# A change to a kernel

A Trainium2 kernel in raw Bass. Each change is traced through the code before it is run; then its result is given, and at the end why.

## The inputs

From the reference program:

~~~python
D_MODEL = 1024
BATCH = 1
SEQ = 256
DEPTH = 2
EPS = 1e-6
PLE_DIM = 256
N_BRANCHES = 4
CONV_CH = 512
CONV_K = 31
SSM_HEADS = 8
SSM_HEAD_DIM = 64
SSM_INNER = SSM_HEADS * SSM_HEAD_DIM
SSM_GROUPS = 2
SSM_STATE = 64
SSM_CONV = 5
SSM_CONV_CH = SSM_INNER + 2 * SSM_GROUPS * SSM_STATE
SSM_CHUNK = 128
ATT_PATTERNS = ((128, 1), (512, 4), (2048, 16))
ATT_GROUPS = len(ATT_PATTERNS)
ATT_HEADS = 8
ATT_HEAD_DIM = 64
ATT_WIDTH = ATT_HEADS * ATT_HEAD_DIM
REL_BUCKETS = 32
REL_MAX_DIST = 1024
FNET_GROUPS = 4
FNET_GROUP_DIM = 128
FNET_WIDTH = FNET_GROUPS * FNET_GROUP_DIM
FFN_DIM = 2816
N_EXPERTS = 8
TOP_K = 2
EXPERT_DIM = 3584
ATT_IN_COLS = 3 * ATT_GROUPS * ATT_WIDTH
CONV_IN_COLS = 2 * CONV_CH
SSM_IN_COLS = SSM_INNER + SSM_CONV_CH + 2 * SSM_HEADS
FNET_IN_COLS = FNET_WIDTH
OFF_CONV = ATT_IN_COLS
OFF_SSM = OFF_CONV + CONV_IN_COLS
OFF_FNET = OFF_SSM + SSM_IN_COLS
IN_COLS = OFF_FNET + FNET_IN_COLS
kernel_name = 'hybrid_parallel_mixer_encoder'
~~~

The reference program's inputs, by name, type and shape:

~~~text
x: float32 [1, 256, 1024]
p: float32 [2, 1, 256, 256]
rel_bias: float32 [32, 24]
norm_mix: float32 [2, 1024]
w_in: float32 [2, 1024, 7440]
conv_dw: float32 [2, 31, 512]
conv_dw_b: float32 [2, 512]
conv_ln_g: float32 [2, 512]
conv_ln_b: float32 [2, 512]
conv_out: float32 [2, 512, 1024]
ssm_conv_w: float32 [2, 5, 768]
ssm_conv_b: float32 [2, 768]
ssm_a_log: float32 [2, 2, 8]
ssm_dt_bias: float32 [2, 2, 8]
ssm_d: float32 [2, 8]
ssm_norm: float32 [2, 512]
ssm_out: float32 [2, 512, 1024]
attn_out: float32 [2, 512, 1024]
fnet_out: float32 [2, 512, 1024]
w_gate: float32 [2, 4, 1024, 1024]
b_gate: float32 [2, 4, 1024]
w_out: float32 [2, 1024, 1024]
norm_ffn: float32 [2, 1024]
ffn_w1: float32 [1, 1024, 2816]
ffn_w3: float32 [1, 1024, 2816]
ffn_w2: float32 [1, 2816, 1024]
moe_router: float32 [1, 1024, 8]
moe_w1: float32 [1, 8, 1024, 3584]
moe_w3: float32 [1, 8, 1024, 3584]
moe_w2: float32 [1, 8, 3584, 1024]
ple_gate: float32 [2, 1024, 1024]
ple_proj: float32 [2, 256, 1024]
final_norm: float32 [1024]
~~~

## The kernel

This version passes the check below. Parts that the changes do not touch are left out, as marked.

~~~python
from contextlib import ExitStack
import math
import numpy as np
import concourse.bass as bass
from concourse import mybir
F32 = mybir.dt.float32
F32R = mybir.dt.float32r
I32 = mybir.dt.int32
U32 = mybir.dt.uint32
ACT = mybir.ActivationFunctionType
ALU = mybir.AluOpType
AX_X = mybir.AxisListType.X
P = 128
D_MODEL = 1024
SEQ = 256
DEPTH = 2
EPS = 1e-6
PLE_DIM = 256
N_BRANCHES = 4
CONV_CH, CONV_K = 512, 31
SSM_HEADS, SSM_HEAD_DIM, SSM_GROUPS, SSM_STATE, SSM_CONV = 8, 64, 2, 64, 5
# ... lines 22 to 24 left out
ATT_GROUPS, ATT_HEADS, ATT_HEAD_DIM = 3, 8, 64
ATT_WIDTH = ATT_HEADS * ATT_HEAD_DIM
REL_BUCKETS, REL_MAX_DIST = 32, 1024
FNET_GROUPS, FNET_GROUP_DIM = 4, 128
FNET_WIDTH = FNET_GROUPS * FNET_GROUP_DIM
FFN_DIM, N_EXPERTS, EXPERT_DIM = 2816, 8, 3584
# ... lines 31 to 35 left out
KT = D_MODEL // P
TT = SEQ // P
CT = CONV_CH // P
XT = SSM_CONV_CH // P
# ... lines 40 to 43 left out
BLK = 2048
RING = 6
COLS = BLK // KT
PROJ_BLOCKS = 29
BRANCH_BLOCKS = 6
MIX_BLOCKS = PROJ_BLOCKS + N_BRANCHES * BRANCH_BLOCKS + 4
MIX_ROUNDS = 10
DENSE_CHUNKS = FFN_DIM // COLS
EXP_CHUNKS = EXPERT_DIM // COLS
# ... lines 53 to 58 stand in the diff
DENSE_UNITS, PASS_UNITS = 6 * DENSE_CHUNKS, 6 * EXP_CHUNKS
DENSE_BLOCKS = 3 * DENSE_CHUNKS
FIRST_BLOCKS = 4
FIRST_UNITS = 4
MAX_PASSES = 2 * N_EXPERTS
# ... lines 64 to 86 left out
N_PROJ = 59
# ... lines 88 to 93 left out
HB = N_BRANCHES // 2
LATE_BLOCKS = HB * BRANCH_BLOCKS + 4
EARLY_BLOCKS = 17
BRANCH_UNITS, LATE_UNITS = 2 * BRANCH_BLOCKS, 2 * LATE_BLOCKS
# ... lines 98 to 101 left out
def trunk_program(nc, x, wm, wd, we, wp, pk_in, cst_in, onehot, relb, out):
    ctx = ExitStack()
    with ctx:
        def sb(name, shape, dt=F32):
            return ctx.enter_context(nc.sbuf_tensor(name, shape, dt))
        def sem(name):
            return ctx.enter_context(nc.semaphore(name))
        scratch = nc.dram_tensor("bias_rows", [ATT_HEADS, ATT_GROUPS, 2 * SEQ], F32)
        with nc.sbuf_tensor("ring", [P, RING, BLK], F32) as ring:
# ... lines 111 to 113 left out
        xn = sb("xn", [P, KT, SEQ])
        mix = sb("mix", [P, KT, SEQ])
        pk = sb("params_sb", [P, PK])
        cst = sb("constants_sb", [P, CK])
        gs = sb("gs", [P, 2, SEQ])
        gt = sb("gt", [P, 2, SEQ])
# ... lines 120 to 122 left out
        cnt = sb("cnt", [P, 4])
        passes_sb = sb("passes", [P, 1], I32)
# ... lines 125 to 128 left out
        def msb(name, shape, dt=F32):
            return mixers.enter_context(nc.sbuf_tensor(name, shape, dt))
# ... lines 131 to 169 left out
        xhi = sb("xhi", [P, KT, SEQ], F32R)
        whi = sb("whi", [P, SLOTS, UNIT], F32R)
        wlo = sb("wlo", [P, SLOTS, UNIT], F32R)
        xlo = sb("xlo", [P, KT, SEQ], F32R)
        hhi = sb("hhi", [P, 2, 2, SEQ], F32R)
        hlo = sb("hlo", [P, 2, 2, SEQ], F32R)
        hs, hid = gs, gt
        yx = sb("yx", [P, D_MODEL])
        gat = sb("gat", [P, TT, P])
        gatw = sb("gatw", [P, TT, P])
        sca = sb("sca", [P, SEQ])
# ... lines 181 to 190 left out
        onehot_sb = ybr_flat[0:REL_BUCKETS + 1, 0:n_oh].rearrange("p (g c) -> p g c", g=ATT_GROUPS)
        relb_sb = ybr_flat[0:REL_BUCKETS + 1, n_oh:n_oh + ATT_GROUPS * ATT_HEADS]
        rows_sb = ybr_flat[0:ATT_HEADS, 2048:2048 + n_oh].rearrange("p (g c) -> p g c", g=ATT_GROUPS)
        ps = ctx.enter_context(nc.psum_tensor("ps", [P, 8 * 512], F32))
        def bank(b, lo=0, n=512):
            return ps[:, 512 * b + lo:512 * b + lo + n]
        def par(name, i=0, n=1):
            return pk[:, AT[name] + i:AT[name] + i + n]
        def con(name, i=0, n=P):
            return cst[:, CAT[name] + i:CAT[name] + i + n]
        s_loaded = [sem(f"ring_loaded{i}") for i in range(RING)]
# ... lines 202 to 204 left out
        s_relT = sem("bias_rows_product")
        s_relL = sem("bias_inputs_loaded")
        s_relC = sem("bias_rows_copied")
        s_relW = sem("bias_rows_written")
        s_pk = sem("params_loaded")
        s_h = sem("h_with_ffn")
        s_hr = sem("h_tile_ready")
        s_sq = sem("squares_ready")
# ... lines 213 to 216 left out
        s_xn = sem("xn_ready")
        s_pj = sem("proj_tile_ready")
# ... lines 219 to 266 left out
        s_wo = sem("w_out_tile_ready")
        s_th = sem("late_unit_hi")
        s_tl = sem("late_unit_lo")
        s_eh = sem("early_unit_hi")
        s_ed = sem("early_unit_lo")
        s_eih = sem("early_input_hi")
        s_eil = sem("early_input_lo")
# ... lines 274 to 279 left out
        s_wh = sem("weight_unit_hi")
        s_wl = sem("weight_unit_lo")
        s_wu = sem("weight_unit_used")
# ... lines 283 to 299 left out
        s_st = sem("scatter_transposed")
# ... lines 301 to 306 stand in the diff
        s_out = sem("out_written")
        s_step = sem("pool_step")
        def wait_block(eng, r, j):
            eng.wait_ge(s_loaded[j % RING], (r + (j // RING + 1)) * 16)
        def load_block(eng, j, src, used=None):
# ... lines 312 to 318 left out
        def mixer_used(l, j):
            if j < PROJ_BLOCKS:
                return s_pj, l * N_PROJ + (2 * j + 2 + (1 if j >= 9 else 0))
            if j < MIX_BLOCKS - LATE_BLOCKS:
                b, k = divmod(j - PROJ_BLOCKS, BRANCH_BLOCKS)
                return s_br, l * (N_BRANCHES * KT) + (b * KT + (2, 4, 4, 6, 8, 8)[k])
            return s_tl, l * LATE_UNITS + 2 * (j - (MIX_BLOCKS - LATE_BLOCKS) + 1)
# ... lines 326 to 332 stand in the diff
            return 2 * j + 2 + (1 if j >= 9 else 0)
        def tile_w(j, half):
            return [ring[:, j % RING, k * COLS + half * P:k * COLS + half * P + P] for k in range(KT)]
        block = ctx.enter_context(nc.Block())
        @block.sync
        def _(sp):
# ... lines 339 to 341 left out
            sp.dma_start(pk[:, :], pk_in[0]).then_inc(s_pk, 16)
            def load_ple(l, used):
                for j in range(PLE_BLOCKS):
# ... lines 345 to 363 stand in the diff
                        for j in range(RING):
                            load_block(sp, j, wd[i * RING + j], split_used(i * RING + j))
                    for j in range(3):
                        load_block(sp, j, wd[DENSE_CHUNKS // 2 * RING + j], split_used(DENSE_BLOCKS - 3 + j))
# ... lines 368 to 374 stand in the diff
                        for j in range(FIRST_BLOCKS, FIRST_BLOCKS + RING):
                            load_block(sp, j, we[i * RING + j], split_used(i * RING + (n * RING + DENSE_BLOCKS + j)))
# ... lines 377 to 387 left out
                    with sp.If(n > N_EXPERTS):
                        with sp.Fori(0, N_EXPERTS * PASS_ROUNDS) as i:
                            load_round(i, N_EXPERTS * PASS_ROUNDS)
# ... lines 391 to 399 stand in the diff
                for k, (a, b) in enumerate(zip(lhs, rhs)):
                    m = pe.matmul(dst, a, b, start=k == 0, stop=k == len(lhs) - 1)
                return m
            def norm_sum(k, j):
                pe.wait_ge(s_sq, k * KT + (j + 1))
                m = pe.matmul(bank(7, 0, SEQ), con("ones"), mix[:, j, :], start=j == 0, stop=j == KT - 1,
                              skip_group_check=True)
                if j == KT - 1:
                    m.then_inc(s_ms, 1)
            def project(l):
                base = l * N_PROJ
                def room(t):
                    if t >= 4:
                        pe.wait_ge(s_pf, base + (t - 3))
                def weights(j, k, lo, n):
# ... lines 415 to 426 stand in the diff
                    for half in range(2):
# ... lines 428 to 430 left out
                def token_major(j, t):
                    for tt in range(TT):
                        room(t + tt)
# ... lines 434 to 444 stand in the diff
                room(t)
                pe.wait_ge(s_pk, l * 16 + 16)
# ... lines 447 to 455 left out
                for j in range(11, 17):
# ... lines 457 to 462 stand in the diff
                    wait_block(pe, l * LAYER0_ROUNDS, j)
# ... lines 464 to 615 left out
            def three(dst, lhs, rhs, first, last):
                pe.matmul(dst, lhs[0], rhs[0], start=first, stop=False, skip_group_check=True)
                pe.matmul(dst, lhs[0], rhs[1], start=False, stop=False, skip_group_check=True)
                return pe.matmul(dst, lhs[1], rhs[0], start=False, stop=last, skip_group_check=True)
            def both(hi, lo, *at):
                return hi[at], lo[at]
# ... lines 622 to 647 left out
            def mix_out(l):
                pe.wait_ge(s_bm, (l + 1) * (N_BRANCHES * KT) + 2)
                units = l * LATE_UNITS + HB * BRANCH_UNITS
                for m_ in range(KT):
                    if m_ >= 4:
                        pe.wait_ge(s_hr, l * (2 * KT) + (m_ - 3))
                    for u in range(2):
                        unit = m_ // 2 * 2 + u
                        pe.wait_ge(s_tl, units + (unit + 1))
                        for k in range(4 * u, 4 * u + 4):
# ... lines 658 to 664 stand in the diff
                        norm_sum(l * 2 + 1, m_ - 2)
                norm_sum(l * 2 + 1, KT - 2)
# ... lines 667 to 720 left out
            def experts(passes):
# ... lines 722 to 740 left out
                def scatter(n, m_):
                    pe.wait_ge(s_ea, n * KT + (m_ + 1))
                    pe.matmul(bank(6 + m_ % 2, 0, SEQ), yx[:, m_ * P:m_ * P + P], sca[:, :],
                              start=True, stop=True).then_inc(s_eo, 1)
# ... lines 745 to 801 left out
                done = pe.snap(passes, min_val=N_EXPERTS, max_val=MAX_PASSES)
# ... lines 803 to 839 stand in the diff
                ssm_prep(l)
                query_key_heads(l)
                ssm_out(l)
# ... lines 843 to 891 stand in the diff
                    early_highs(2 * pair + 4)
# ... lines 893 to 1005 left out
            def attention(l):
# ... lines 1007 to 1011 left out
                for j in range(2):
# ... lines 1013 to 1022 stand in the diff
            def late_first(l):
# ... lines 1024 to 1026 left out
            def branches(l):
                free_after = (2, 2, 4, 4, 4, 4, 6, 6, 8, 8, 8, 8)
                with act.Fori(HB, N_BRANCHES) as b:
                    done = l * (N_BRANCHES * KT) + b * KT
# ... lines 1031 to 1043 left out
                            highs_of(6 + (0, 2, 6)[m_ // 2], (2, 4, 2)[m_ // 2])
                act.wait_ge(s_br, (l + 1) * (N_BRANCHES * KT))
# ... lines 1046 to 1055 stand in the diff
                act.wait_ge(s_wu, units + (u + 1))
                lo = (first + u) % 2 * UNIT
                act.activation(whi[:, slot, :], ring[:, j % RING, lo:lo + UNIT], ACT.Copy).then_inc(s_wh, 1)
            def highs(units, first, n, r, j):
                for u in range(n):
                    high(units, first, u, r, j + (first % 2 + u) // 2)
            def dense():
# ... lines 1063 to 1069 stand in the diff
                        act.wait_ge(s_hm, c)
                    act.activation(hs[:, :, :], ps[:, 0:1024].rearrange("p (b t) -> p b t", b=2)[:, :, 0:SEQ],
# ... lines 1072 to 1093 left out
            def experts():
                act.wait_ge(s_rr, 1)
                n_p = act.value_load(passes_sb[0:1, 0:1], min_val=N_EXPERTS, max_val=MAX_PASSES)
                def tokens(n):
                    for j in range(2):
                        act.wait_ge(s_xg, n * 2 + (j + 1))
                        act.activation(xhi[:, 4 * j:4 * j + 4, 0:P], bank(6 + j).rearrange("p (c t) -> p c t", c=4),
                                       ACT.Copy).then_inc(s_xgc, 1)
                def sums(n):
# ... lines 1103 to 1111 stand in the diff
                    r = q * PASS_ROUNDS + r0
                    def chunk(k, cc, j, rr):
                        act.wait_ge(s_wu, u0 + (SLOTS if cc == 0 else k * 6 + (SLOTS - 2)))
                        act.wait_ge(s_hm, c0 + k)
                        act.activation(hs[:, 0, :], bank(cc % 2, 0, SEQ), ACT.Silu).then_inc(s_si, 1)
                        highs(u0 + (k * 6 + 4), 2, 2, rr, j)
                        if cc == EXP_CHUNKS - 2:
                            act.wait_ge(s_st, q + 1)
                            act.activation(sca[:, :], bank(6, 0, SEQ), ACT.Copy).then_inc(s_stc, 1)
                        act.wait_ge(s_ht, c0 + k + (1 - DENSE_CHUNKS))
                        act.activation(hhi[:, cc % 2, :, 0:P], bank(2 + cc % 2, 0, SEQ).rearrange(
                            "p (h t) -> p h t", h=2), ACT.Copy).then_inc(s_hh, 1)
                        if cc == 0:
                            sums(q)
                        for u in range(2, 6):
                            high(u0 + (k * 6 + 4), 2, u, rr, j + u // 2)
                    for k in range(4):
                        chunk(k, k, 4 + 3 * k, r)
                    with act.Fori(2, EXP_CHUNKS // 2 - 1) as i:
                        for c in range(2):
                            chunk(i * 2 + c, 4 + c, 4 + 3 * c, r + i)
                    k = EXP_CHUNKS - 2
                    chunk(k, k, 4 + 3 * k, r)
# ... lines 1135 to 1186 stand in the diff
                for u in range(2):
                    dve.wait_ge(s_eh, l * (2 * EARLY_BLOCKS) + (2 * j + u + 1))
                    cols = slice(u * UNIT, u * UNIT + UNIT)
                    dve.tensor_tensor(ring_lo[:, j % RING, cols], ring[:, j % RING, cols],
                                      whi[:, (2 * j + u) % SLOTS, :], ALU.subtract).then_inc(s_ed, 1)
            def glu_pair(l, pair):
                dve.wait_ge(s_pf, l * N_PROJ + (4 * pair + 4))
# ... lines 1194 to 1205 stand in the diff
                glu_pair(l, 0)
                early_low(l, 5)
                early_low(l, 6)
                glu_pair(l, 1)
            def conv(l, first, last):
                n = l * (CT * CONV_K)
                for op in range(first, last):
# ... lines 1213 to 1215 left out
                    col = par("conv_dw", op)
# ... lines 1217 to 1418 left out
            def attention(l):
                with dve.Fori(0, HB) as i:
# ... lines 1421 to 1430 stand in the diff
                    dve.wait_ge(s_ih, l * KT + (first + k + 1))
                    dve.tensor_tensor(xlo[:, 2 * k:2 * k + 2, :], src[:, 2 * k:2 * k + 2, :], xhi[:, 2 * k:2 * k + 2, :],
                                      ALU.subtract).then_inc(s_il, 1)
            def branches(l):
# ... lines 1435 to 1437 left out
                with dve.Fori(HB, N_BRANCHES) as b:
                    units = l * LATE_UNITS + b * BRANCH_UNITS + (-HB * BRANCH_UNITS)
# ... lines 1440 to 1447 left out
                    for m_ in range(0, KT, 2):
                        gated(l, b, m_, 4, 4)
                        gated(l, b, m_ + 1, 4, 4)
                        if m_ < 6:
# ... lines 1452 to 1461 stand in the diff
            def low(units, first, u, r, j):
                slot = (first + u) % SLOTS
                dve.wait_ge(s_wh, units + (u + 1))
                lo = (first + u) % 2 * UNIT
                dve.tensor_tensor(wlo[:, slot, :], ring[:, j % RING, lo:lo + UNIT], whi[:, slot, :],
                                  ALU.subtract).then_inc(s_wl, 1)
            def lows(units, first, n, j):
# ... lines 1469 to 1479 stand in the diff
                        dve.wait_ge(s_hl, c)
# ... lines 1481 to 1493 left out
                        chunk(i * 2 + (c + 1), (c + 1) % 2, 6, i * 12 + (14 + 6 * c), 7 + 3 * c)
# ... lines 1495 to 1504 stand in the diff
                    nonlocal done
# ... lines 1506 to 1518 left out
                        link(dve.tensor_scalar(oh[:, tt, c, :], con("experts", 0, N_EXPERTS), topf[:, tt, c:c + 1], None,
                                               ALU.is_equal))
# ... lines 1521 to 1547 left out
            def experts():
# ... lines 1549 to 1562 left out
                def add(n, m_):
                    dve.wait_ge(s_eo, n * KT + (m_ + 1))
                    if m_ == 0:
# ... lines 1566 to 1573 stand in the diff
                    def chunk(k, cc, j):
# ... lines 1575 to 1595 left out
                    chunk(k, k, 4 + 3 * k)
# ... lines 1597 to 1623 stand in the diff
                conv(l, 8, 16)
# ... lines 1625 to 1638 left out
                ssm_out(l)
# ... lines 1640 to 1653 stand in the diff
                pad = PAD if t is glu else SPAD
# ... lines 1655 to 1659 left out
            def load_bias(l, i, slot):
                for tt in range(TT):
                    src = bass.AP(tensor=scratch.ap().tensor,
                                  offset=(i * 2 + slot) * (ATT_GROUPS * 2 * SEQ) + tt * P,
# ... lines 1664 to 1670 stand in the diff
                pool.wait_ge(s_pj, l * N_PROJ + T_Q)
                pool.sem_inc(s_step, 1)
                with pool.Fori(0, SSM_HEADS // SSM_GROUPS) as hh:
                    pool.wait_ge(s_dtc, l * DTC + DTC)
                    n = l * SSM_HEADS + hh * 2
                    for g in range(SSM_GROUPS):
                        pool.wait_ge(s_r, n + (g + 1))
                        for d in range(2):
                            for tt in range(TT):
                                col = dta[:, tt, bass.ds(hh + (d * SSM_HEADS + g * 4), 1)]
# ... lines 1681 to 1738 left out
    norm = 1.0 / math.sqrt(SEQ * FNET_GROUP_DIM)
# ... lines 1740 to 1742 left out
             "before": t[:, None] < t[None], "ones": np.ones((P, P)), "slots": np.tile(t, (P, 1)),
# ... lines 1744 to 1749 left out
        half, hb = window // (2 * dil), REL_BUCKETS // 2
# ... lines 1751 to 1808 left out
~~~

## The check

Each version is built for the chip and then run in the instruction-level simulator with its race detector on. The run must end, and the outputs must be finite and agree with the reference within bounds. A version can fail by a data race, a semaphore race, a deadlock, NaN or inf, wrong values, a read of memory that it has not written, or a refusal by the build. The simulator fills memory that was never written with NaN and refuses most reads of bytes that still belong to an earlier tile.

## Change 1, to the kernel above

~~~diff
--- before.py
+++ after.py
@@ -53,6 +53,9 @@
 DENSE_ROUNDS = (3 * DENSE_CHUNKS + RING - 1) // RING
 PASS_ROUNDS = 3 * EXP_CHUNKS // RING
 PLE_BLOCKS = 5
+PLE_UNITS = 2 * (PLE_BLOCKS - 1)
+PLE_SLOT = ((0, 1, 2, 3, 4, 5, 2, 3), (2, 3, 4, 5, 0, 1, 4, 5))
+OUT_SLOT = (0, 1, 2, 3, 4, 5, 2, 3)
 LAYER0_ROUNDS = MIX_ROUNDS + DENSE_ROUNDS + 1
 UNIT = BLK // 2
 SLOTS = 6
@@ -301,6 +304,11 @@
         s_stc = sem("scatter_copied")
         s_eo = sem("expert_out_tile")
         s_ea = sem("expert_out_added")
+        s_pp = sem("ple_projections_ready")
+        s_uh = sem("ple_unit_hi")
+        s_ul = sem("ple_unit_lo")
+        s_phh = sem("ple_input_hi")
+        s_phl = sem("ple_input_lo")
         s_pl = sem("ple_tile_ready")
         s_pg = sem("ple_gate_ready")
         s_pt = sem("ple_term_ready")
@@ -326,7 +334,9 @@
         def split_used(block):
             return s_wl, 2 * block + (2 - 2 * RING)
         def ple_used(l, j):
-            return s_pl, l * KT + (KT + (KT if j == PLE_BLOCKS - 1 else 2 * j + 2))
+            return (s_pp, l + 1) if j == PLE_BLOCKS - 1 else (s_ul, l * PLE_UNITS + 2 * j + 2)
+        def ple_round(l):
+            return LAYER0_ROUNDS + MIX_ROUNDS + 1 if l else MIX_ROUNDS + DENSE_ROUNDS
         def xn_high(k):
             return (hhi if k < KT // 2 else hlo)[:, k % 4 // 2, k % 2, :]
         def proj_tiles(j):
@@ -345,19 +355,19 @@
                     load_block(sp, j, wp[l, j], used(j))
                 for j in range(PLE_BLOCKS, RING):
                     skip_block(sp, j, used(j))
-            with sp.Fori(0, DEPTH) as l:
+            for l in range(DEPTH):
                 for j in range(MIX_BLOCKS):
-                    if j < PLE_BLOCKS:
-                        used = ple_used(l - 1, j)
+                    if j < RING:
+                        used = ple_used(l - 1, j) if l and j < PLE_BLOCKS else None
                     else:
-                        used = mixer_used(l, j - RING) if j >= RING else None
+                        used = mixer_used(l, j - RING)
                     load_block(sp, j, wm[l, j], used)
                 for j in range(MIX_BLOCKS, MIX_ROUNDS * RING):
                     skip_block(sp, j, mixer_used(l, j - RING))
                 def first_used(j):
                     at = MIX_ROUNDS * RING - RING + j
                     return mixer_used(l, at) if at < MIX_BLOCKS else None
-                with sp.If(l < 1):
+                if l < 1:
                     for j in range(RING):
                         load_block(sp, j, wd[j], first_used(j))
                     with sp.Fori(1, DENSE_CHUNKS // 2) as i:
@@ -368,7 +378,7 @@
                     for j in range(3, RING):
                         skip_block(sp, j, split_used(DENSE_BLOCKS - 3 + j))
                     load_ple(0, lambda j: split_used(DENSE_BLOCKS + 3 + j) if j < 3 else None)
-                with sp.Else():
+                else:
                     for j in range(RING):
                         load_block(sp, j, we[j], first_used(j))
                     def load_round(i, n):
@@ -391,9 +401,10 @@
                         finish(MAX_PASSES)
                     with sp.Else():
                         finish(N_EXPERTS)
-            sp.wait_ge(s_xn, KT * (2 * DEPTH + 1))
-            sp.dma_start(out, xn[:, :, :]).then_inc(s_out, 16)
-            sp.wait_ge(s_out, 16)
+            for j in range(0, KT, 2):
+                sp.wait_ge(s_xn, KT * (2 * DEPTH) + j + 2)
+                sp.dma_start(out[:, j:j + 2, :], xn[:, j:j + 2, :]).then_inc(s_out, 16)
+            sp.wait_ge(s_out, 16 * KT // 2)
         @block.tensor
         def _(pe):
             def chain(dst, lhs, rhs):
@@ -415,12 +426,21 @@
                     at = (k % 4) * COLS + lo
                     return (whi[:, (2 * j + k // 4) % SLOTS, at:at + n],
                             ring_lo[:, j % RING, k * COLS + lo:k * COLS + lo + n])
+                def first_block():
+                    for k in range(KT):
+                        if k % 4 == 0:
+                            pe.wait_ge(s_ed, l * (2 * EARLY_BLOCKS) + (k // 4 + 1))
+                        if k % 2 == 0:
+                            pe.wait_ge(s_eil, l * 4 + (k // 2 + 1))
+                        for half in range(2):
+                            m = three(bank(half, 0, SEQ), weights(0, k, half * P, P), (xn_high(k), xlo[:, k, :]),
+                                      k == 0, k == KT - 1)
+                            if k == KT - 1:
+                                m.then_inc(s_pj, 1)
                 def product(dst, j, operands, first):
                     for k in range(KT):
                         if first and k % 4 == 0:
                             pe.wait_ge(s_ed, l * (2 * EARLY_BLOCKS) + (2 * j + k // 4 + 1))
-                        if first and j == 0 and k % 2 == 0:
-                            pe.wait_ge(s_eil, l * 4 + (k // 2 + 1))
                         m = three(dst, *operands(k), k == 0, k == KT - 1)
                     m.then_inc(s_pj, 1)
                 def feature_major(j, t):
@@ -434,11 +454,13 @@
                         sl = slice(tt * P, tt * P + P)
                         product(bank((t + tt) % 4, 0, COLS), j,
                                 lambda k: ((xn_high(k)[:, sl], xlo[:, k, sl]), weights(j, k, 0, COLS)), tt == 0)
-                pe.wait_ge(s_xn, l * (2 * KT) + KT)
-                t = 0
-                for j in range(7):
+                first_block()
+                t = 2
+                for j in range(1, 7):
                     feature_major(j, t)
                     t += 2
+                    if l == 0 and j == 3:
+                        bias_rows()
                 for j in range(7, 9):
                     token_major(j, t)
                     t += 2
@@ -457,6 +479,13 @@
                     token_major(j, t)
                     t += 2
                 assert t == T_Q
+            def bias_rows():
+                pe.wait_ge(s_relL, 32)
+                for g in range(ATT_GROUPS):
+                    m = pe.matmul(ps[0:ATT_HEADS, (4 + g) * 512:(4 + g) * 512 + 512],
+                                  relb_sb[:, g * ATT_HEADS:(g + 1) * ATT_HEADS],
+                                  onehot_sb[:, g, :], start=True, stop=True)
+                m.then_inc(s_relT, 1)
             def query_key(l, t):
                 j = 17 + t // 2
                 if t % 2 == 0:
@@ -658,7 +687,7 @@
                             if k % 2 == 0:
                                 pe.wait_ge(s_il, l * KT + (4 + k // 2 + 1))
                             col = (k % 4) * COLS + (m_ % 2) * P
-                            m = three(bank(m_ % 4, 0, SEQ), both(whi, wlo, slice(None), unit % SLOTS, slice(col, col + P)),
+                            m = three(bank(m_ % 4, 0, SEQ), both(whi, wlo, slice(None), OUT_SLOT[unit], slice(col, col + P)),
                                       both(xhi, xlo, slice(None), k), k == 0, k == KT - 1)
                     m.then_inc(s_wo, 1)
                     if m_ >= 2:
@@ -803,37 +832,46 @@
                 pe.wait_ge(s_edc, done + 1)
                 pe.wait_ge(s_stc, done + 1)
                 for m_ in range(KT):
-                    scatter(done, m_)
+                    if m_ >= 4:
+                        pe.wait_ge(s_h, KT + (m_ - 3))
+                    pe.matmul(bank(4 + m_ % 4, 0, SEQ), yx[:, m_ * P:m_ * P + P], sca[:, :],
+                              start=True, stop=True).then_inc(s_eo, 1)
             def ple(l, passes):
-                pe.wait_ge(s_h, l + 1)
-                r = l * (LAYER0_ROUNDS - DENSE_ROUNDS) + pe.snap(passes, min_val=0, max_val=MAX_PASSES) * PASS_ROUNDS \
-                    + l + (MIX_ROUNDS + DENSE_ROUNDS)
-                wait_block(pe, r, 4)
+                r = ple_round(l)
+                if l:
+                    r = pe.snap(passes, min_val=0, max_val=MAX_PASSES) * PASS_ROUNDS + r
+                wait_block(pe, r, PLE_BLOCKS - 1)
                 for m_ in range(KT):
-                    if m_ % 2 == 0:
-                        wait_block(pe, r, m_ // 2)
+                    m = chain(bank(m_ // 2, m_ % 2 * SEQ, SEQ),
+                              [ring[:, PLE_BLOCKS - 1, c * D_MODEL + m_ * P:c * D_MODEL + m_ * P + P]
+                               for c in range(PLE_DIM // P)],
+                              [par("p", c * SEQ, SEQ) for c in range(PLE_DIM // P)])
+                m.then_inc(s_pp, 1)
+                for m_ in range(KT):
+                    if m_ >= 3:
+                        pe.wait_ge(s_pg, l * KT + (m_ - 2))
+                    for k in range(KT):
+                        u = m_ // 2 * 2 + k // 4
+                        if m_ % 2 == 0 and k % 4 == 0:
+                            pe.wait_ge(s_ul, l * PLE_UNITS + (u + 1))
+                        if m_ == 0 and k % 2 == 0:
+                            pe.wait_ge(s_phl, l * 4 + (k // 2 + 1))
+                        col = (k % 4) * COLS + (m_ % 2) * P
+                        m = three(bank(4 + m_ % 3, 0, SEQ), both(whi, wlo, slice(None), PLE_SLOT[l][u], slice(col, col + P)),
+                                  both(xhi, xlo, slice(None), k), k == 0, k == KT - 1)
+                    m.then_inc(s_pl, 1)
                     if m_ >= 2:
-                        pe.wait_ge(s_pt, l * KT + (m_ - 1))
-                    chain(bank(2 * (m_ % 2), 0, SEQ), [ring[:, 4, c * D_MODEL + m_ * P:c * D_MODEL + m_ * P + P]
-                                                      for c in range(PLE_DIM // P)],
-                          [par("p", c * SEQ, SEQ) for c in range(PLE_DIM // P)])
-                    m = chain(bank(2 * (m_ % 2) + 1, 0, SEQ), tile_w(m_ // 2, m_ % 2), [h[:, k, :] for k in range(KT)])
-                    m.then_inc(s_pl, 1)
-            pe.sem_inc(s_pl, KT)
+                        norm_sum(l * 2 + 2, m_ - 2)
+                norm_sum(l * 2 + 2, KT - 2)
+                norm_sum(l * 2 + 2, KT - 1)
             pe.sem_inc(s_wu, SLOTS)
             pe.sem_inc(s_r, 2)
             pe.sem_inc(s_s, 1)
             passes = pe.alloc_register("passes_pe")
-            pe.wait_ge(s_relL, 32)
-            for g in range(ATT_GROUPS):
-                m = pe.matmul(ps[0:ATT_HEADS, g * 512:g * 512 + 512],
-                              relb_sb[:, g * ATT_HEADS:(g + 1) * ATT_HEADS],
-                              onehot_sb[:, g, :], start=True, stop=True)
-            m.then_inc(s_relT, 1)
             pe.wait_ge(s_cst, 16)
             for j in range(KT):
                 norm_sum(0, j)
-            with pe.Fori(0, DEPTH) as l:
+            for l in range(DEPTH):
                 project(l)
                 fnet(l)
                 x_token_major(l)
@@ -843,49 +881,62 @@
                 attention(l)
                 branches(l)
                 mix_out(l)
-                pe.reg_mov(passes, 0)
-                with pe.If(l < 1):
+                if l < 1:
                     dense()
-                with pe.Else():
+                else:
                     route()
                     experts(passes)
                 ple(l, passes)
-                for j in range(KT):
-                    norm_sum(l * 2 + 2, j)
         @block.scalar
         def _(act):
-            def squares(ready):
-                for j in range(KT):
-                    if ready is not None:
-                        act.wait_ge(s_hr, ready + (j + 1))
-                    act.activation(mix[:, j, :], h[:, j, :], ACT.Square).then_inc(s_sq, 1)
+            def square(ready, j):
+                if ready is not None:
+                    act.wait_ge(s_hr, ready + (j + 1))
+                act.activation(mix[:, j, :], h[:, j, :], ACT.Square).then_inc(s_sq, 1)
             def norm_root(k):
                 act.wait_ge(s_var, k + 1)
                 act.activation(rms_t[:, 1, :], rms_t[:, 0, :], ACT.Sqrt).then_inc(s_sd, 1)
+            def early_high(l, j):
+                if j < EARLY_BLOCKS:
+                    if j >= 3:
+                        act.wait_ge(s_pj, l * N_PROJ + proj_tiles(j - 3))
+                    elif l:
+                        act.wait_ge(s_pl, (l - 1) * KT + (2, KT, 6)[j])
+                    act.wait_ge(s_loaded[j % RING], (l * LAYER0_ROUNDS + (j // RING + 1)) * 16)
+                    for u in range(2):
+                        act.activation(whi[:, (2 * j + u) % SLOTS, :], ring[:, j % RING, u * UNIT:u * UNIT + UNIT],
+                                       ACT.Copy).then_inc(s_eh, 1)
             def project(l):
                 base = l * N_PROJ
                 def tile(t, dst, func=ACT.Copy, rows=(0, SEQ)):
                     act.wait_ge(s_pj, base + (t + 1))
                     act.activation(dst, bank(t % 4, *rows), func).then_inc(s_pf, 1)
                 def early_highs(j):
-                    if j < EARLY_BLOCKS:
-                        if j >= 3:
-                            act.wait_ge(s_pj, base + proj_tiles(j - 3))
-                        act.wait_ge(s_loaded[j % RING], (l * LAYER0_ROUNDS + (j // RING + 1)) * 16)
-                        for u in range(2):
-                            act.activation(whi[:, (2 * j + u) % SLOTS, :], ring[:, j % RING, u * UNIT:u * UNIT + UNIT],
-                                           ACT.Copy).then_inc(s_eh, 1)
-                early_highs(0)
-                early_highs(1)
-                for k in range(4):
-                    act.wait_ge(s_xn, l * (2 * KT) + (2 * k + 2))
-                    act.activation((hhi if k < 2 else hlo)[:, k % 2, :, :], xn[:, 2 * k:2 * k + 2, :],
-                                   ACT.Copy).then_inc(s_eih, 1)
+                    early_high(l, j)
+                def input_highs(first, last):
+                    for k in range(first, last):
+                        act.wait_ge(s_xn, l * (2 * KT) + (2 * k + 2))
+                        act.activation((hhi if k < 2 else hlo)[:, k % 2, :, :], xn[:, 2 * k:2 * k + 2, :],
+                                       ACT.Copy).then_inc(s_eih, 1)
+                if l == 0:
+                    early_highs(0)
+                    input_highs(0, 2)
+                    early_highs(1)
+                    input_highs(2, 4)
+                else:
+                    early_highs(1)
+                    input_highs(0, 4)
                 early_highs(2)
                 act.wait_ge(s_pk, l * 16 + 16)
                 for pair in range(2):
                     for c in range(2):
                         tile(4 * pair + c, glu_a[:, pair, c, :])
+                    if l == 0 and pair == 1:
+                        act.wait_ge(s_relT, 1)
+                        act.activation(rows_sb, ps[0:ATT_HEADS, 4 * 512:7 * 512].rearrange("p (g c) -> p g c", g=3),
+                                       ACT.Copy).then_inc(s_relC, 1)
+                        act.wait_ge(s_relC, 1)
+                        act.dma_start(scratch.ap(), rows_sb).then_inc(s_relW, 16)
                     early_highs(2 * pair + 3)
                     for c in range(2):
                         tile(4 * pair + 2 + c, glu_s[:, pair, c, :], ACT.Sigmoid)
@@ -1013,10 +1064,10 @@
                     m = act.activation(ybr[:, ATT * CT + 2 * j:ATT * CT + 2 * j + 2, ::-1],
                                        bank(j).rearrange("p (c t) -> p c t", c=2), ACT.Copy)
                 m.then_inc(s_yba, 1)
-            def late_high(u, r, j):
+            def late_high(u, r, j, slot=None):
                 act.wait_ge(s_loaded[j % RING], (r + (j // RING + 1)) * 16)
                 lo = u % 2 * UNIT
-                act.activation(whi[:, u % SLOTS, :], ring[:, j % RING, lo:lo + UNIT], ACT.Copy).then_inc(s_th, 1)
+                act.activation(whi[:, u % SLOTS if slot is None else slot, :], ring[:, j % RING, lo:lo + UNIT], ACT.Copy).then_inc(s_th, 1)
             def late_inputs(l):
                 for k in range(4):
                     act.activation(xhi[:, 2 * k:2 * k + 2, :], xn[:, 2 * k:2 * k + 2, :], ACT.Copy).then_inc(s_ih, 1)
@@ -1046,10 +1097,22 @@
                 for k in range(4):
                     act.wait_ge(s_bm, l * (N_BRANCHES * KT) + ((N_BRANCHES - 1) * KT + 2 * k + 4))
                     act.activation(xhi[:, 2 * k:2 * k + 2, :], mix[:, 2 * k:2 * k + 2, :], ACT.Copy).then_inc(s_ih, 1)
-                for u in range(2, 8):
-                    if u >= SLOTS:
-                        act.wait_ge(s_wo, l * KT + 2)
+                for u in range(2, 6):
                     late_high(u, l * LAYER0_ROUNDS + N_BRANCHES, PROJ_BLOCKS + u // 2)
+                for m_ in range(KT):
+                    if m_ == 3:
+                        act.wait_ge(s_wo, l * KT + 4)
+                        for u in range(6, 8):
+                            late_high(u, l * LAYER0_ROUNDS + N_BRANCHES, PROJ_BLOCKS + u // 2, OUT_SLOT[u])
+                    if m_ == 5:
+                        first_highs(l)
+                    square(l * (2 * KT), m_)
+            def first_highs(l):
+                act.wait_ge(s_wo, l * KT + 2)
+                if l == 0:
+                    highs(0, 0, 2, MIX_ROUNDS, 0)
+                else:
+                    highs(DENSE_UNITS, 0, 2, LAYER0_ROUNDS + MIX_ROUNDS, 0)
             def high(units, first, u, r, j):
                 slot = (first + u) % SLOTS
                 act.wait_ge(s_loaded[j % RING], (r + (j // RING + 1)) * 16)
@@ -1063,7 +1126,7 @@
                 for k in range(4):
                     act.wait_ge(s_xn, KT + 2 * k + 2)
                     act.activation(xhi[:, 2 * k:2 * k + 2, :], xn[:, 2 * k:2 * k + 2, :], ACT.Copy).then_inc(s_xh, 1)
-                highs(0, 0, 8, MIX_ROUNDS, 0)
+                highs(2, 2, 6, MIX_ROUNDS, 1)
                 def chunk(c, par_, n, units, r, j, first=False):
                     act.wait_ge(s_wu, (4 if first else c * 6 + 2) + SLOTS)
                     if not first:
@@ -1103,9 +1166,10 @@
                     act.wait_ge(s_wu, n * PASS_UNITS + (DENSE_UNITS + FIRST_UNITS + SLOTS))
                     act.activation(yx[:, :], ps[:, 4 * 512:6 * 512], ACT.Copy).then_inc(s_edc, 1)
                 r0 = LAYER0_ROUNDS + MIX_ROUNDS
+                highs(DENSE_UNITS + 2, 2, 2, r0, 1)
+                highs(DENSE_UNITS + 4, 4, 2, r0, 2)
                 tokens(0)
-                highs(DENSE_UNITS, 0, 4, r0, 0)
-                highs(DENSE_UNITS + 4, 4, 4, r0, 2)
+                highs(DENSE_UNITS + 6, 0, 2, r0, 3)
                 with act.Fori(0, n_p) as q:
                     c0 = q * EXP_CHUNKS + DENSE_CHUNKS
                     u0 = q * PASS_UNITS + (DENSE_UNITS + FIRST_UNITS)
@@ -1135,52 +1199,76 @@
                     tokens(q + 1)
                     chunk(k + 1, k + 1, 7 + 3 * k, r)
                 sums(n_p)
-            def ple(l):
+                return n_p
+            def ple(l, n_p=None):
+                r = ple_round(l)
+                if l:
+                    r = n_p * PASS_ROUNDS + r
+                def unit(u):
+                    j = u // 2
+                    if u >= SLOTS:
+                        act.wait_ge(s_pl, l * KT + 4)
+                    elif l == 0:
+                        act.wait_ge(s_wu, DENSE_UNITS + (u + 1))
+                    elif u == 2:
+                        act.wait_ge(s_wl, n_p * PASS_UNITS + (DENSE_UNITS + FIRST_UNITS + 4))
+                    act.wait_ge(s_loaded[j], (r + 1) * 16)
+                    act.activation(whi[:, PLE_SLOT[l][u], :], ring[:, j, u % 2 * UNIT:u % 2 * UNIT + UNIT],
+                                   ACT.Copy).then_inc(s_uh, 1)
+                for u in range(4):
+                    unit(u)
+                for k in range(4):
+                    act.wait_ge(s_h, l * KT + (2 * k + 2))
+                    act.activation(xhi[:, 2 * k:2 * k + 2, :], h[:, 2 * k:2 * k + 2, :], ACT.Copy).then_inc(s_phh, 1)
+                unit(4)
+                unit(5)
                 for m_ in range(KT):
-                    act.wait_ge(s_pl, l * KT + (KT + m_ + 1))
+                    if m_ == 3:
+                        unit(6)
+                        unit(7)
+                    if m_ == 5 and l < DEPTH - 1:
+                        early_high(l + 1, 0)
+                    act.wait_ge(s_pl, l * KT + (m_ + 1))
                     if m_ >= 2:
                         act.wait_ge(s_pt, l * KT + (m_ - 1))
-                    act.activation(gs[:, m_ % 2, :], bank(2 * (m_ % 2) + 1, 0, SEQ), ACT.Tanh,
-                                   scale=0.5).then_inc(s_pg, 1)
+                    act.activation(gs[:, m_ % 2, :], bank(4 + m_ % 3, 0, SEQ), ACT.Tanh, scale=0.5).then_inc(s_pg, 1)
+                    if m_ >= 1:
+                        square(l * (2 * KT) + KT, m_ - 1)
+                square(l * (2 * KT) + KT, KT - 1)
             act.dma_start(relb_sb, relb).then_inc(s_relL, 16)
             act.wait_ge(s_x, 16)
-            squares(None)
-            act.wait_ge(s_relT, 1)
-            act.activation(rows_sb, ps[0:ATT_HEADS, 0:3 * 512].rearrange("p (g c) -> p g c", g=3),
-                           ACT.Copy).then_inc(s_relC, 1)
-            act.wait_ge(s_relC, 1)
-            act.dma_start(scratch.ap(), rows_sb).then_inc(s_relW, 16)
-            with act.Fori(0, DEPTH) as l:
+            for j in range(KT):
+                square(None, j)
+            for l in range(DEPTH):
                 norm_root(l * 2)
                 project(l)
                 fnet(l)
                 query_key_heads(l)
                 attention(l)
                 branches(l)
-                squares(l * (2 * KT))
                 norm_root(l * 2 + 1)
-                with act.If(l < 1):
+                if l < 1:
                     dense()
-                with act.Else():
+                    ple(l)
+                else:
                     route()
-                    experts()
-                ple(l)
-                squares(l * (2 * KT) + KT)
-                with act.If(l < DEPTH - 1):
+                    ple(l, experts())
+                if l < DEPTH - 1:
                     act.dma_start(pk[:, :], pk_in[DEPTH - 1]).then_inc(s_pk, 16)
             norm_root(2 * DEPTH)
         @block.vector
         def _(dve):
             def gain(k, j):
                 return cst[:, bass.ds(k * KT + (CAT["gains"] + j), 1)]
-            def norm(k):
+            def norm_scale(k):
                 dve.wait_ge(s_ms, k + 1)
                 dve.tensor_scalar(rms_t[:, 0, :], bank(7, 0, SEQ), 1.0 / D_MODEL, EPS, ALU.mult,
                                   ALU.add).then_inc(s_var, 1)
                 dve.wait_ge(s_sd, k + 1)
                 dve.reciprocal(rstd[:, :], rms_t[:, 1, :]).then_inc(s_rs, 1)
                 dve.wait_ge(s_rs, k + 1)
-                for j in range(KT):
+            def norm_out(k, first, last):
+                for j in range(first, last):
                     dve.scalar_tensor_tensor(out=xn[:, j, :], in0=h[:, j, :], scalar=gain(k, j), in1=rstd[:, :],
                                              op0=ALU.mult, op1=ALU.mult).then_inc(s_xn, 1)
             def early_low(l, j):
@@ -1194,12 +1282,20 @@
                 dve.tensor_tensor(glu[:, 2 * pair:2 * pair + 2, PAD:PAD + SEQ], glu_a[:, pair, :, :],
                                   glu_s[:, pair, :, :], ALU.mult).then_inc(s_glu, 1)
             def early(l):
-                for k in range(4):
+                def input_low(k):
                     dve.wait_ge(s_eih, l * 4 + (k + 1))
                     dve.tensor_tensor(xlo[:, 2 * k:2 * k + 2, :], xn[:, 2 * k:2 * k + 2, :],
                                       (hhi if k < 2 else hlo)[:, k % 2, :, :], ALU.subtract).then_inc(s_eil, 1)
-                    if k == 0:
-                        early_low(l, 0)
+                norm_scale(l * 2)
+                norm_out(l * 2, 0, 4)
+                if l == 0:
+                    early_low(l, 0)
+                input_low(0)
+                norm_out(l * 2, 4, 6)
+                input_low(1)
+                norm_out(l * 2, 6, 8)
+                input_low(2)
+                input_low(3)
                 for j in range(1, 5):
                     early_low(l, j)
                 dve.wait_ge(s_pk, l * 16 + 16)
@@ -1421,10 +1517,11 @@
                     dve.wait_ge(s_mz, l + 1)
                     for half in range(2):
                         pair(l, i, half)
-            def late_low(units, u, j):
+            def late_low(units, u, j, slot=None):
+                slot = u % SLOTS if slot is None else slot
                 dve.wait_ge(s_th, units + (u + 1))
                 lo = u % 2 * UNIT
-                dve.tensor_tensor(wlo[:, u % SLOTS, :], ring[:, j % RING, lo:lo + UNIT], whi[:, u % SLOTS, :],
+                dve.tensor_tensor(wlo[:, slot, :], ring[:, j % RING, lo:lo + UNIT], whi[:, slot, :],
                                   ALU.subtract).then_inc(s_tl, 1)
             def input_low(l, first, src):
                 for k in range(4):
@@ -1452,10 +1549,15 @@
                             lows_of(6 + (0, 2, 6)[m_ // 2], (2, 4, 2)[m_ // 2])
                 dve.wait_ge(s_bm, (l + 1) * (N_BRANCHES * KT) + 2)
                 input_low(l, 4, mix)
-                for u in range(2, 8):
+                for u in range(2, 6):
                     late_low(l * LATE_UNITS + HB * BRANCH_UNITS, u, PROJ_BLOCKS + u // 2)
             def mix_out(l):
                 for m_ in range(KT):
+                    if m_ == 4:
+                        for u in range(6, 8):
+                            late_low(l * LATE_UNITS + HB * BRANCH_UNITS, u, PROJ_BLOCKS + u // 2, OUT_SLOT[u])
+                    if m_ == 6:
+                        lows(l * DENSE_UNITS, 0, 2, 0)
                     dve.wait_ge(s_wo, l * KT + (m_ + 1))
                     dve.scalar_tensor_tensor(out=h[:, m_, :], in0=bank(m_ % 4, 0, SEQ), scalar=0.5, in1=h[:, m_, :],
                                              op0=ALU.mult, op1=ALU.add).then_inc(s_hr, 1)
@@ -1469,11 +1571,18 @@
                 for u in range(n):
                     low(units, first, u, 0, j + (first % 2 + u) // 2)
             def dense():
-                for k in range(4):
+                def input_low(k):
                     dve.wait_ge(s_xh, k + 1)
                     dve.tensor_tensor(xlo[:, 2 * k:2 * k + 2, :], xn[:, 2 * k:2 * k + 2, :], xhi[:, 2 * k:2 * k + 2, :],
                                       ALU.subtract).then_inc(s_xl, 1)
-                lows(0, 0, 8, 0)
+                norm_out(1, 0, 4)
+                input_low(0)
+                norm_out(1, 4, 6)
+                input_low(1)
+                norm_out(1, 6, 8)
+                input_low(2)
+                input_low(3)
+                lows(2, 2, 6, 1)
                 def chunk(c, par_, n, units, j, first=False):
                     dve.wait_ge(s_si, c + 1)
                     if not first:
@@ -1495,10 +1604,12 @@
                 c = DENSE_CHUNKS - 2
                 chunk(c, c % 2, 4, 8 + 6 * c, 4 + 3 * c)
                 chunk(c + 1, (c + 1) % 2, 0, 0, 0)
+                for u in range(4):
+                    ple_low(0, u)
                 dve.wait_ge(s_wu, DENSE_UNITS + SLOTS)
                 for m_ in range(KT):
-                    i = dve.tensor_tensor(h[:, m_, :], h[:, m_, :], bank(4 + m_ // 2, (m_ % 2) * SEQ, SEQ), ALU.add)
-                i.then_inc(s_h, 1)
+                    dve.tensor_tensor(h[:, m_, :], h[:, m_, :], bank(4 + m_ // 2, (m_ % 2) * SEQ, SEQ),
+                                      ALU.add).then_inc(s_h, 1)
             def route():
                 done = 0
                 def link(i, s=s_rc):
@@ -1566,8 +1677,10 @@
                         dve.wait_ge(s_ea, n * KT + 2)
                     dve.tensor_tensor(h[:, m_, :], h[:, m_, :], bank(6 + m_ % 2, 0, SEQ), ALU.add).then_inc(s_ea, 1)
                 one_hots(0)
+                lows(DENSE_UNITS + 2, 2, 2, 1)
+                lows(DENSE_UNITS + 4, 4, 2, 2)
                 tokens(0)
-                lows(DENSE_UNITS, 0, 8, 0)
+                lows(DENSE_UNITS + 6, 0, 2, 3)
                 with dve.Fori(0, n_p) as q:
                     c0 = q * EXP_CHUNKS + DENSE_CHUNKS
                     u0 = q * PASS_UNITS + (DENSE_UNITS + FIRST_UNITS)
@@ -1597,27 +1710,43 @@
                     tokens(q + 1)
                     chunk(k + 1, k + 1, 7 + 3 * k)
                 for m_ in range(KT):
-                    add(n_p, m_)
-                dve.memset(cnt[:, 3:4], 0.0).then_inc(s_h, 1)
+                    dve.wait_ge(s_eo, n_p * KT + (m_ + 1))
+                    dve.tensor_tensor(h[:, m_, :], h[:, m_, :], bank(4 + m_ % 4, 0, SEQ), ALU.add).then_inc(s_h, 1)
+                for u in range(4):
+                    ple_low(1, u)
+            def ple_low(l, u):
+                dve.wait_ge(s_uh, l * PLE_UNITS + (u + 1))
+                lo = u % 2 * UNIT
+                dve.tensor_tensor(wlo[:, PLE_SLOT[l][u], :], ring[:, u // 2, lo:lo + UNIT], whi[:, PLE_SLOT[l][u], :],
+                                  ALU.subtract).then_inc(s_ul, 1)
             def ple(l):
-                dve.wait_ge(s_h, l + 1)
+                for k in range(4):
+                    dve.wait_ge(s_phh, l * 4 + (k + 1))
+                    dve.tensor_tensor(xlo[:, 2 * k:2 * k + 2, :], h[:, 2 * k:2 * k + 2, :], xhi[:, 2 * k:2 * k + 2, :],
+                                      ALU.subtract).then_inc(s_phl, 1)
+                ple_low(l, 4)
+                ple_low(l, 5)
+                dve.wait_ge(s_pp, l + 1)
                 for m_ in range(KT):
+                    if m_ == 3:
+                        ple_low(l, 6)
+                        ple_low(l, 7)
+                    if m_ == 6 and l < DEPTH - 1:
+                        early_low(l + 1, 0)
                     dve.wait_ge(s_pg, l * KT + (m_ + 1))
-                    dve.scalar_tensor_tensor(out=mix[:, m_, :], in0=gs[:, m_ % 2, :], scalar=1.0,
-                                             in1=bank(2 * (m_ % 2), 0, SEQ), op0=ALU.add, op1=ALU.mult).then_inc(s_pt, 1)
-                dve.wait_ge(s_pt, l * KT + KT)
-                for m_ in range(KT):
-                    dve.scalar_tensor_tensor(out=h[:, m_, :], in0=mix[:, m_, :], scalar=0.5, in1=h[:, m_, :],
+                    dve.scalar_tensor_tensor(out=gt[:, m_ % 2, :], in0=gs[:, m_ % 2, :], scalar=1.0,
+                                             in1=bank(m_ // 2, m_ % 2 * SEQ, SEQ), op0=ALU.add,
+                                             op1=ALU.mult).then_inc(s_pt, 1)
+                    dve.wait_ge(s_pt, l * KT + (m_ + 1))
+                    dve.scalar_tensor_tensor(out=h[:, m_, :], in0=gt[:, m_ % 2, :], scalar=0.5, in1=h[:, m_, :],
                                              op0=ALU.mult, op1=ALU.add).then_inc(s_hr, 1)
             dve.sem_inc(s_bm, 2)
             dve.sem_inc(s_ea, 2)
             dve.wait_ge(s_zero, 2)
             dve.wait_ge(s_cst, 16)
-            with dve.Fori(0, DEPTH) as l:
-                norm(l * 2)
-                dve.wait_ge(s_pk, l * 16 + 16)
+            for l in range(DEPTH):
+                early(l)
                 dve.tensor_scalar(half_b[:, :], par("b_gate", 0, N_BRANCHES * KT), 0.5, None, ALU.mult)
-                early(l)
                 early_low(l, 7)
                 conv(l, 0, 8)
                 early_low(l, 8)
@@ -1640,14 +1769,16 @@
                 attention(l)
                 branches(l)
                 mix_out(l)
-                norm(l * 2 + 1)
-                with dve.If(l < 1):
+                norm_scale(l * 2 + 1)
+                if l < 1:
                     dense()
-                with dve.Else():
+                else:
+                    norm_out(l * 2 + 1, 0, KT)
                     route()
                     experts()
                 ple(l)
-            norm(2 * DEPTH)
+            norm_scale(2 * DEPTH)
+            norm_out(2 * DEPTH, 0, KT)
         @block.gpsimd
         def _(pool):
             for t in (glu, xbcp):
@@ -1664,7 +1795,7 @@
                                   ap=[[1, P], [2 * SEQ, ATT_GROUPS], [1, SEQ]])
                     dst = bias[slot][:, tt, :].rearrange("p (g k) -> p g k", g=ATT_GROUPS)
                     pool.dma_start(dst, src).then_inc(s_bia[slot], 16)
-            with pool.Fori(0, DEPTH) as l:
+            for l in range(DEPTH):
                 pool.wait_ge(s_glu, l * 2 + 1)
                 pool.sem_inc(s_step, 1)
                 load_bias(l, 0, 0)
~~~

### Trace

1. Hunks in order.
 - Constants: PLE_SLOT, OUT_SLOT, PLE_UNITS = 8. Five semaphores: s_pp, s_uh, s_ul, s_phh, s_phl.
 - `ple_used` now waits on s_pp or s_ul. `ple_round` is added.
 - SP: static layer loop, ring slots 0 to 5 at layer start, output in four DMAs.
 - PE: `first_block` (banks 0, 1), `bias_rows` moved into project (banks 4 to 6), OUT_SLOT in mix_out, last scatter on banks 4 to 7, new `ple` (projections in banks 0 to 3, gates in 4 to 6, norm in 7).
 - ACT: squares interleaved, `early_high` hoisted, `first_highs`, late units 6 and 7 delayed, ple units.
 - DVE: norm split, ple lows, s_h counted per tile, gt in place of mix.
 - Pool: static loop.

2. Ring at the layer turn. Does wm[1,0] overwrite PLE block 0 too soon? The load waits s_ul >= 2. Both lows of block 0 read the ring after the highs they subtract, so ACT and DVE are finished. Blocks 1 to 3 wait 4, 6, 8. Block 4 is read only by PE projections, and s_pp >= 1 follows the last one. Slot 5 held a skipped block, whose earlier dense block was covered by the `split_used(DENSE_BLOCKS - 3 + j)` skip.

3. Round numbers. l=0 gives MIX_ROUNDS + DENSE_ROUNDS = 16, and the old formula gives 16 too. For l=1 the old sum is (LAYER0_ROUNDS - DENSE_ROUNDS) + 1 + MIX_ROUNDS + DENSE_ROUNDS + 7n = LAYER0_ROUNDS + MIX_ROUNDS + 1 + 7n, the same as the new one.

4. Ple slots, l=0. Unit u waits s_wu >= 66+u+1. With the initial 6 and 66 dense units the final value is 72, so u=5 is met exactly, and value 67+u means unit 60+u, in slot u, was used. Units 6 and 7 reuse slots 2 and 3, read at m=2,3; `s_pl >= 4` closes both. The DVE low follows s_uh, so wlo is covered too.

5. Ple slots, l=1. `sums(n_p)` waits s_wu >= 84n+76, that is 70+84n used units. ACT has run ahead to unit 84n+73, whose surplus occupies slots 4, 5, 0, 1. Slots 2 and 3 are free, and PLE_SLOT[1] starts there. At u=2 the wait `s_wl >= n*84+74` covers the surplus lows that still read whi. Units 6 and 7 in slots 4, 5 wait for m=3. No slot is overwritten early.

6. Early high of layer 1. Slots 0, 1 need m=0,1 done: s_pl >= 2. Slots 2, 3 also held units 6, 7: value KT. Slots 4, 5 held units 4, 5: value 6. All match `(2, KT, 6)[j]`. s_eh at l=0 ends at 34, and DVE waits 35 and 36 at m=6, while ACT produces them at m=5 before it needs s_pl 6. No cycle.

7. mix_out. Unit 6 goes to slot 2, after s_wo +4. Does PE wait in a circle? PE m=3 needs only units 2, 3, then `norm_sum` of tile 1, squared by ACT at m=1. PE m=4 needs s_hr 1. ACT at m=3 passes after PE m=3, DVE makes the lows at m=4, and PE needs them at m=6. `first_highs` at m=5 waits s_wo 2, and ring 0 loading waits s_tl 28 (block 54, out units 2, 3), already reached. DVE lows at m=6 have s_wo 6 behind them. wd[2] waits s_tl 32, reached at DVE m=4. It progresses.

8. Dense and expert heads. `highs(2, 2, 6, MIX_ROUNDS, 1)` takes slots 2,3,4,5,0,1, after norm_root, which follows all of mix_out on PE. In experts, units 68 to 71 wait 69 to 72, reached by then; units 72, 73 in slots 0, 1 come after tokens on both ACT and DVE, the same order.

9. PSUM in ple. Projections no longer wait s_h. Could a reader still be on banks 0 to 3? In dense the last down products needed hhi/hlo, derived from those banks, so the reads are over; in experts the last down products needed hhi/hlo too, and the surplus gate and up results are unread. Two projection groups share a bank one after the other: the second start clears bits, not data, as the Trainium skill says in its PSUM page, and the first needs no further accumulation. Gate bank 4+m%3 is reused after `s_pg >= m-2`, the tanh of tile m-3. Banks 4 to 7 had DVE adds; s_phl comes after all of them in DVE's stream. Layer 1's first_block on banks 0, 1 waits s_eil, after DVE ple.

10. Last scatter. Banks 4, 5 were copied (s_edc). Banks 6, 7 were read by ACT and DVE tokens(n_p), before `chunk(k + 1, ...)`, whose first two highs and lows PE consumed. m>=4 waits s_h 8+(m-3), matching the per-tile increments.

11. Ple flow. ACT at m squares m-1 after tanh(m); DVE tile m-1 needs only s_pg m. PE norm_sum(m-2) needs ACT at m-1, which needs s_pl m, already given. gt is read after `s_pt >= m+1`. The gs rewrite waits s_pt m-1. h is read by ACT before s_phh, DVE updates after s_phh 4.

12. bias_rows. PE issues it after t=7; room(7) needs s_pf 4, from pair 0. Block 3's highs are made in pair 0. ACT then meets s_relT in pair 1 after tiles 4, 5. No cycle. Banks 4 to 6 are untouched by t%4, and later PE work waits on s_pf values after the copy. onehot_sb and rows_sb lie in ybr_flat; the s_relW wait and first ybr writers are left out. DVE's conv starts after s_pf 8, hence after the row copy, but its order against the scratch DMA cannot be seen.

13. Parameters. half_b moved after `dve.wait_ge(s_pk, l * 16 + 16)` inside early. The pk reload follows ACT's last s_pl wait, after PE's par("p") reads. Layer 1 reads wait s_pk 32.

14. Norm order. DVE l=0: tiles 0 to 3, early_low(0), input_low(0); ACT gives block 0 highs first, then input highs on s_xn 2, 4. Dense: s_xh 1 needs s_xn 10, given before. Counts stay 8 per norm. first_block increments s_pj twice, so t=2 is right.

15. Output. Waits 34, 36, 38, 40; four increments of 16 and a final wait of 64, full completion.

16. Weighing. No fault was found in printed lines. The riskiest new access is whi slots 4, 5 in the second ple, closed by the s_wl wait at u == 2. What remains is the hidden ybr order and int-plus-register expressions from static l. A pass is expected.

Verdict before the run: it passes the check (chance of passing: 80 in 100).

### Result

The version passed the check. It also gave the right result on a Trainium2 chip.

## Why change 1 passed

A near version failed with a data race:

~~~text
RaceCondition: Single-core race (core 0)
WRITE(whi) without proper synchronization with prior op READ(whi) which is DVE instruction #2457, but this WRITE is only synchronized with DVE instructions through #2454.
Prior Instruction I-12430 : DVE TensorTensor wait:S[weight_unit_hi]>=R[DVE_tmp_12427] out=[dt.float32r@wlo_set:[[6144, 128], [1, 1024]]] in=[dt.float32@ring_set+6144:[[12288, 128], [1, 1024]], dt.float32r@whi_set:[[6144, 128], [1, 1024]]] op=AluOpType.subtract  update:S[weight_unit_lo]++1
[cut]
~~~

From that version to this one:

~~~diff
--- before.py
+++ after.py
@@ -55,5 +55,5 @@
 PLE_BLOCKS = 5
 PLE_UNITS = 2 * (PLE_BLOCKS - 1)
-PLE_SLOT = (0, 1, 2, 3, 4, 5, 2, 3)
+PLE_SLOT = ((0, 1, 2, 3, 4, 5, 2, 3), (2, 3, 4, 5, 0, 1, 4, 5))
 OUT_SLOT = (0, 1, 2, 3, 4, 5, 2, 3)
 LAYER0_ROUNDS = MIX_ROUNDS + DENSE_ROUNDS + 1
@@ -858,5 +858,5 @@
                             pe.wait_ge(s_phl, l * 4 + (k // 2 + 1))
                         col = (k % 4) * COLS + (m_ % 2) * P
-                        m = three(bank(4 + m_ % 3, 0, SEQ), both(whi, wlo, slice(None), PLE_SLOT[u], slice(col, col + P)),
+                        m = three(bank(4 + m_ % 3, 0, SEQ), both(whi, wlo, slice(None), PLE_SLOT[l][u], slice(col, col + P)),
                                   both(xhi, xlo, slice(None), k), k == 0, k == KT - 1)
                     m.then_inc(s_pl, 1)
@@ -1211,6 +1211,8 @@
                     elif l == 0:
                         act.wait_ge(s_wu, DENSE_UNITS + (u + 1))
+                    elif u == 2:
+                        act.wait_ge(s_wl, n_p * PASS_UNITS + (DENSE_UNITS + FIRST_UNITS + 4))
                     act.wait_ge(s_loaded[j], (r + 1) * 16)
-                    act.activation(whi[:, PLE_SLOT[u], :], ring[:, j, u % 2 * UNIT:u % 2 * UNIT + UNIT],
+                    act.activation(whi[:, PLE_SLOT[l][u], :], ring[:, j, u % 2 * UNIT:u % 2 * UNIT + UNIT],
                                    ACT.Copy).then_inc(s_uh, 1)
                 for u in range(4):
@@ -1716,5 +1718,5 @@
                 dve.wait_ge(s_uh, l * PLE_UNITS + (u + 1))
                 lo = u % 2 * UNIT
-                dve.tensor_tensor(wlo[:, PLE_SLOT[u], :], ring[:, u // 2, lo:lo + UNIT], whi[:, PLE_SLOT[u], :],
+                dve.tensor_tensor(wlo[:, PLE_SLOT[l][u], :], ring[:, u // 2, lo:lo + UNIT], whi[:, PLE_SLOT[l][u], :],
                                   ALU.subtract).then_inc(s_ul, 1)
             def ple(l):
~~~

The riskiest spot is the start of the second `ple`. When `sums(n_p)` ends, s_wu guarantees 84n+70 used units, but ACT has produced units up to index 84n+73. The surplus units 84n+70 to 84n+73 sit in slots 4, 5, 0, 1, and DVE may still be reading them in `low`. PE use of the slots does not cover those DVE reads.

The near version wrote its first unit to slot 0. The message's DVE read is this surplus low: it waits on `weight_unit_hi`, reads `whi_set` at slot 0 and `ring_set+6144`. Since 6144 = 3 * 2048, that is ring block 3. The last chunk starts at 7 + 3 * 12 = 43, and its fifth unit uses block 45, with 45 % 6 = 3. So it is unit 84n+72. The write is not named; likely it is ple unit 0.

Here `PLE_SLOT[1]` begins with slots 2 and 3, whose units 84n+68 and 84n+69 PE has used. Before u == 2, ACT waits for s_wl >= 84n+74, which is every surplus low; it protects slots 4, 5, 0 and 1.

The rule, from the message and the code: a slot read by other engines may be rewritten by ACT only after a wait that covers every such reader, DVE included.

The trace in hindsight. Step 5 decided it, naming the surplus slots 4, 5, 0, 1 and the s_wl wait of 84n+74; the near run confirms that hazard. Step 12 left the s_relW wait and the first ybr writers open, as left-out lines; steps 9 and 10 also rest on expert chunk lines not printed. The pass settles for the simulator the ybr order and the static `l` mixed with registers; the chip's right result is its own evidence. The recounts hold: round 28 in step 3, s_tl 28 and 32 in step 7, s_xn 34 to 40 and the final 64 in step 15.

To carry over. When a new phase reuses slots of a pipeline that runs ahead, count the units produced but never consumed and check that each reader of their slots, the engine making the low parts included, is covered by a wait before the first rewrite.
